# A change to a kernel

A Trainium2 kernel in raw Bass. Each change is traced through the code before it is run; then its result is given, and at the end why.

## The inputs

From the reference program:

~~~python
D_MODEL = 1024
BATCH = 1
SEQ = 512
DEPTH = 1
EPS = 1e-6
NEG_INF = -1e30
A_HEADS = 8
A_HEAD_DIM = 64
A_WIDTH = A_HEADS * A_HEAD_DIM
DILATED_PATTERNS = ((128, 1), (512, 4), (2048, 16))
A_BLOCK = 64
REL_BUCKETS = 32
REL_MAX_DISTANCE = 1024
B_HEADS = 8
B_Q_LORA = 256
B_KV_LORA = 128
B_QK_NOPE = 64
B_QK_ROPE = 32
B_V_DIM = 64
B_WIDTH = B_HEADS * B_V_DIM
ROPE_THETA = 10000.0
B_Q_BLOCK = 128
MIX_WIDTH = A_WIDTH + B_WIDTH
IN_PROJ_WIDTH = 3 * A_WIDTH + B_Q_LORA + B_KV_LORA + B_QK_ROPE
N_GROUPS = 4
EXPERTS_PER_GROUP = 8
N_EXPERTS = N_GROUPS * EXPERTS_PER_GROUP
TOP_K_IN_GROUP = 2
EXPERT_FF = 256
MOE_BLOCK = 128
HG_HEADS = 8
HG_DK = 128
HG_DV = D_MODEL // HG_HEADS
HG_DIM_K = HG_HEADS * HG_DK
HG_DIM_V = HG_HEADS * HG_DV
RET_HEADS = 4
RET_DK = 256
RET_DV = 256
RET_DIM_K = RET_HEADS * RET_DK
RET_DIM_V = RET_HEADS * RET_DV
ROPE_BASE = 10000.0
MAX_POS_OFFSET = 4096
CHUNK = 64
N_EXPERTS_2 = N_GROUPS * EXPERTS_PER_GROUP
TOP_K = 2
D_EXPERT = 512
def setup_inputs(seed=0):
    out = dict(first_inputs(seed))
    for name, value in second_inputs(seed + 1).items():
        if name != "x":
            out[name + "_2"] = value
    return out
def setup_inputs(seed=0):
    import zlib
    import numpy as np
    out = dict(_drawn_inputs(seed))
    spreads = {}
    factors = {'b_router_group': 4.236, 'b_router_expert': 5.145, 'b_group_2': 3.414}
    for name, (base, spread) in spreads.items():
        noise = np.random.default_rng([zlib.crc32(name.encode()), seed]).standard_normal(out[name].shape)
        drawn = base * np.exp(spread * noise) if base else spread * noise
        out[name] = __import__('jax').numpy.asarray(drawn.astype(out[name].dtype))
    for name, factor in factors.items():
        out[name] = (out[name] * factor).astype(out[name].dtype)
    return out
~~~

## The kernel

This version passes the check below. Parts that the changes do not touch are left out, as marked.

~~~python
from contextlib import ExitStack
import itertools
import numpy as np
import concourse.bass as bass
from concourse import mybir
F32 = mybir.dt.float32
I32 = mybir.dt.int32
ALU = mybir.AluOpType
ACT = mybir.ActivationFunctionType
AX_X = mybir.AxisListType.X
P = 128
SEQ = 512
NT = SEQ // P
D = 1024
KD = D // P
# ... lines 16 to 24 left out
REL_BUCKETS, REL_MAX = 32, 1024
B_HEADS, Q_LORA, KV_LORA, NOPE, ROPE, V_DIM = 8, 256, 128, 64, 32, 64
C_WIDTH = Q_LORA + KV_LORA + ROPE
PAIRS = A_HEADS // 2
G_HEADS = 8
LEVELS = 7
# ... lines 31 to 33 left out
HG_ORDER = (0, 4, 1, 2, 3)
# ... lines 35 to 55 left out
class Count:
    def __init__(self, sem):
        self.sem, self.base, self.n = sem, 0, 0
    def up(self, k=1):
        self.n += k
        return self.sem, k
    def now(self):
        return self.sem, self.base + self.n
    def loop(self, i, per_turn):
        self.start, self.per_turn = self.base + self.n, per_turn
        self.base, self.n = i * per_turn + self.start, 0
    def loop_end(self, turns):
        assert self.n == self.per_turn, (self.n, self.per_turn)
        self.base, self.n = 0, self.start + turns * self.per_turn
def bucket_table():
    rel = (SEQ - 1) - np.arange(2 * SEQ)
    half, exact = REL_BUCKETS // 2, REL_BUCKETS // 4
# ... lines 73 to 80 left out
def rope_tables():
    half = ROPE // 2
# ... lines 83 to 124 left out
def build(nc, A, out):
    ctx = ExitStack()
    with ctx:
# ... lines 128 to 131 left out
        bank = [ctx.enter_context(nc.psum_tensor(f"bank{b}", [P, 512], F32)) for b in range(8)]
# ... lines 133 to 136 left out
        hT = sb("hT", [P, KD, SEQ])
        gains = sb("gains", [P, 3, KD])
        stat = sb("stat", [P, 64])
        stream = sb("stream", [P, 96 * 256])
        work = sb("work", [P, 19 * 1024])
# ... lines 142 to 195 left out
        relb = work[0:REL_BUCKETS + 1, 6 * SEQ:6 * SEQ + A_HEADS]
# ... lines 197 to 199 left out
        g_row = stream[:, 23552:24576]
# ... lines 201 to 205 left out
        masks = sb("masks", [P, LEVELS, P], mybir.dt.uint8)
        masks_wide = stream[:, 8192:8192 + LEVELS * P].bitcast(I32)
        head_row = sb("head_row", [P, 6, G_HEADS])
        oTh, at = cut(0, G_HEADS, SEQ)
# ... lines 210 to 216 left out
        Q, at = cut(at, SEQ)
        F, at = cut(at, 2, SEQ)
        sig, at = cut(at, SEQ)
        sqr, at = cut(at, SEQ)
        root, at = cut(at, SEQ)
        gate, at = cut(at, SEQ)
        V, at = cut(at, NT, P)
# ... lines 224 to 237 left out
        rattn, at = cut(at, NT, SEQ)
        cosr, sinr, ang, turns_ = (stream[:, 20480 + n * SEQ:20480 + (n + 1) * SEQ] for n in range(4))
# ... lines 240 to 246 stand in the diff
        ln_row = [stream[:, 20480:21504], stream[:, 21504:22528]]
        quarter = lambda a: a.rearrange("p (k n) -> p k n", k=4)
        hT_part = {(a, b): hT[:, 4 * a:4 * a + 4, b * 256:b * 256 + 256] for a in range(2) for b in range(2)}
        hT_sum = [quarter(stream[:, a:a + D]) for a in (8192, 9216, 10240, 22528)]
        w_sum = [[quarter(stream[:, a + n * SEQ:a + n * SEQ + SEQ]) for n in range(4)] for a in (0, 2048, 4096)]
# ... lines 252 to 257 stand in the diff
        rates = sb("rates", [P, 1])
        lb_in, h_copy = sem("lb_in"), sem("h_copy")
        hg_in = [sem(f"hg_in{c}") for c in range(5)]
        lb_ready = sem("lb_ready")
        (hp_done, h_sig, h_F, h_V, h_q, h_gate, h_init, l_done, h_upd, h_base, h_far, h_av, h_sq, h_nm, h_var,
         h_root, h_fin, h_keys) = (sem(n) for n in ("hp_done h_sig h_F h_V h_q h_gate h_init l_done h_upd h_base h_far h_av"
# ... lines 264 to 277 left out
        dve_own, act_own, pool_own = Count(sem("dve_own")), Count(sem("act_own")), Count(sem("pool_own"))
        fills_ready, table_mm, table_ready = sem("fills_ready"), sem("table_mm"), sem("table_ready")
        normed, tr_done, hT_ready = (sem(n) for n in ("normed", "tr_done", "hT_ready"))
        var_ready, root_ready = sem("var_ready"), sem("root_ready")
        proj_done, q_ready, k_ready, v_ready = (sem(n) for n in ("proj_done", "q_ready", "k_ready", "v_ready"))
# ... lines 283 to 286 left out
        c_done, c_ready, c_root, cn_ready, ct_done, ct_ready = (
            sem(n) for n in ("c_done", "c_ready", "c_root", "cn_ready", "ct_done", "ct_ready"))
# ... lines 289 to 306 left out
        def attention_pe(pe):
            def project(p, c, part=0, parts=1):
                if c == 0:
                    pe.wait_ge(w_pair_in[p % 2], 48 * (p // 2) + 48)
                if p and part == 0:
                    pe.wait_ge((q_ready, k_ready, v_ready)[c], p)
# ... lines 313 to 325 left out
                if part == parts - 1:
                    last.then_inc(proj_done, 1)
            def scores(p, i):
                n = p * NT + i
                if i == 0:
                    pe.wait_ge(q_ready, queries_ready(p))
                    pe.wait_ge(k_ready, p + 1)
# ... lines 333 to 349 left out
            def sums(p):
                pe.wait_ge(sums_ready, 2 * p + 1)
                pe.wait_ge(o_ready, p)
                pe.wait_ge(v_ready, min(p + 2, PAIRS))
                if p >= PAIRS - 1:
                    pe.wait_ge(k_ready, min(p + 3, 2 * PAIRS))
# ... lines 356 to 371 left out
            def values(p, i):
                n = p * NT + i
                if i == 0:
                    pe.wait_ge(out_copied, p)
                    if is_a(p):
                        pe.wait_ge(v_ready, p + 1)
                    else:
                        pe.wait_ge(vb_ready, NT)
                pe.wait_ge(pt_ready, 2 * n + 2)
                for j in range(2):
                    col = (p % PAIRS) * P + j * A_DIM
                    last = pe.matmul(bank[4][64 * j:64 * j + 64, :], (vA if is_a(p) else vB)[:, i, col:col + A_DIM],
                                     PT[:, j, i % 2, :], start=i == 0, stop=i == NT - 1)
                last.then_inc(av_done, 1)
# ... lines 386 to 703 left out
        def attention_act(act):
# ... lines 705 to 723 left out
            def values(p):
                act.wait_ge(proj_done, 3 * p + 3)
                act.activation(vA[:, :, p * P:(p + 1) * P], bank[5][:, :].rearrange("p (a b) -> p a b", a=NT),
                               ACT.Copy).then_inc(v_ready, 1)
# ... lines 728 to 734 left out
            def second_exp(p, i):
                n = p * NT + i
                for j in range(2):
                    to = PT[:, j, i % 2, :]
# ... lines 739 to 851 left out
        def fold_dve(dve, s, i, gain, banks=None):
            for h in range(2):
                dve.wait_ge(tr_done, (s * NT + i) * 2 + h + 1)
                src = bank[banks[h] if banks else 4 + (i % 2) * 2 + h][:, :].rearrange("p (a b) -> p a b", a=NT)
# ... lines 856 to 990 left out
            def step(ins):
                ins.then_inc(*dve_own.up())
                dve.wait_ge(*dve_own.now())
# ... lines 994 to 1080 left out
            def step(ins):
                ins.then_inc(*dve_own.up())
                dve.wait_ge(*dve_own.now())
# ... lines 1084 to 1268 left out
        def experts_pe(pe, m):
            def pair(i, b, slots, y_free, tokens):
# ... lines 1271 to 1282 left out
                if not y_free:
                    pe.wait_ge(*after(first_in, m.past * 3 + 2))
# ... lines 1285 to 1290 left out
            def further(i, q, b):
                pe.wait_ge(m.xg_in[1 - b], q * 16 + 16)
                pe.sem_inc(passed, 1)
# ... lines 1294 to 1298 left out
        def experts_act(act, m):
            def pair(i, y_free):
# ... lines 1301 to 1309 left out
                act.activation(m.y[:, 0, :], bank[4][:, :], ACT.Copy).then_inc(m.y_ready, 1)
            turns(lambda i, b: pair(i, i > 0))
            spare(act, blocks_needed(act, m), lambda i, q, b: pair(i, True))
        def tokens_dve(dve, m, i, b, first_bank=0):
            dve.wait_ge(m.xt_done, i + 1)
            for half in range(2):
                src = bank[first_bank + half][:, :].rearrange("p (k t) -> p k t", k=4)
# ... lines 1317 to 1323 left out
        def lists_dve(dve, m):
            def step(ins):
                ins.then_inc(*dve_own.up())
                dve.wait_ge(*dve_own.now())
            dve.wait_ge(*after(numbered, m.past * 3 + 3))
            step(dve.tensor_copy(m.entry, bank[7][:, 0:BLOCKS]))
            step(dve.tensor_scalar(m.second, m.entry, float(SEQ), -float(SEQ), ALU.is_ge, ALU.mult))
            for h in range(2):
                half = slice(h * 64, h * 64 + 64)
                dve.tensor_tensor(m.index_f[half, 0:PAIRS_ALL], m.entry[half, h::2], m.second[half, h::2],
                                  ALU.add).then_inc(*dve_own.up())
                step(dve.tensor_scalar(m.index_f[half, PAIRS_ALL:], m.entry[half, :], 2.0, float(h), ALU.mult, ALU.add))
            dve.tensor_copy(m.index_i, m.index_f).then_inc(first_in[0], 1)
        def experts_dve(dve, m, scale_rows=lambda: None):
            def pair(i, y_free, tokens):
# ... lines 1339 to 1346 left out
                dve.tensor_copy(m.hT, bank[6][:, 0:m.ff].rearrange("p (c t) -> p c t", c=m.fc)).then_inc(m.ht_ready, 1)
# ... lines 1348 to 1357 left out
            def body(i, b):
                pair(i, i > 0, (lambda: tokens_dve(dve, m, i + 1, 1 - b)) if i < PAIRS_MAIN - 1 else lambda: None)
            def further(i, q, b):
                tokens_dve(dve, m, i, 1 - b)
                pair(i, True, lambda: None)
# ... lines 1363 to 1369 left out
        def view(start, *dims):
            one = work[:, start:start + 1]
            return bass.AP(one.tensor, one.offset, [list(one.ap[0])] + [list(d) for d in dims])
# ... lines 1373 to 1376 left out
        def all_halves(start, b, step):
            return view(start, (SEQ, 2), (2 * b, SEQ // (2 * b)), (step, b))
        tiles_diag = view(attn_at, (SEQ + P, NT), (1, P))
        pairs_off = view(attn_at + P, (2 * SEQ + 2 * P, 2), (SEQ - P, 2), (1, P))
        four_tiles = lambda b: b[:, :].rearrange("p (a t) -> p a t", a=NT)
        def hg_proj(pe, x, c, part, parts):
            if part == 0:
                pe.wait_ge(hg_in[c], x * 16 + 16)
            if c < 4:
                n = KD // parts
                for k in range(part * n, part * n + n):
                    last = pe.matmul(bank[4 + c % 2][:, :], w_hg[:, c, k, :], hT[:, k, :], start=k == 0, stop=k == KD - 1)
            else:
                n = NT // parts
                for i in range(part * n, part * n + n):
                    for k in range(KD):
                        last = pe.matmul(bank[6][:, i * P:(i + 1) * P], hT[:, k, i * P:(i + 1) * P], w_hg[:, c, k, :],
# ... lines 1394 to 1399 stand in the diff
            hg_proj(pe, 0, 1, 0, 1)
            pe.wait_ge(h_q, 1)
            hg_proj(pe, 0, 2, 0, 1)
            pe.wait_ge(h_F, 1)
            hg_proj(pe, 0, 3, 0, 1)
            def head(h, more):
# ... lines 1406 to 1413 stand in the diff
                    last = pe.matmul(bank[0][:, i * P:(i + 1) * P], ksum[:, i * P:(i + 1) * P], Q[:, i * P:(i + 1) * P],
# ... lines 1415 to 1421 stand in the diff
                    b = 1 << (n - 1)
                    if n == 2:
                        pe.wait_ge(h_base, h + 1)
                    pe.wait_ge(h_keys, h * LEVELS + n)
                    for i in range(NT):
                        last = pe.matmul(bank[n % 2][:, i * P:(i + 1) * P], keys[:, i * P:(i + 1) * P], both_queries(b, i),
# ... lines 1428 to 1446 stand in the diff
                        if n == 3:
                            pe.wait_ge(h_V, x)
                        ret_proj(pe, 0, (n + 1) // 2, (n + 1) % 2, 2)
                pe.wait_ge(h_upd, h * 8 + 7)
                for m, (a, t, arrays) in enumerate(((0, 1, (0, 2)), (1, 0, (3, 1)), (2, 3, (0, 2)), (3, 2, (3, 1)))):
                    last = pe.matmul(bank[0][:, m * P:(m + 1) * P], X[:, arrays[0], a * P:(a + 1) * P],
# ... lines 1453 to 1459 stand in the diff
                    last = pe.matmul(bank[1 + back][:, (a % 2) * 256:(a % 2 + 1) * 256], X[:, 3 * back, a * P:(a + 1) * P],
                                     X[:, 2 - back, (1 - back) * 256:(2 - back) * 256], start=True, stop=True)
                    if a % 2:
                        last.then_inc(l_done, 1)
                pe.wait_ge(h_copy, h * LEVELS + LEVELS)
                pe.wait_ge(h_far, h * 3 + 3)
                pe.wait_ge(h_V, h + 1)
                for a in range(NT):
# ... lines 1468 to 1474 stand in the diff
                head(h, True)
            head(G_HEADS - 1, False)
        def hg_act(act):
            act.wait_ge(lb_ready, 1)
            act.activation(head_row[:, 0, :], head_row[:, 4, :], ACT.Sigmoid).then_inc(lb_ready, 1)
# ... lines 1480 to 1505 stand in the diff
                    act.wait_ge(h_init, h + 1)
                else:
                    act.wait_ge(h_upd, h * 8 + n - 1)
                dst = keys.rearrange("p (m h b) -> p m h b", h=2, b=b)
# ... lines 1510 to 1525 stand in the diff
                    act.wait_ge(l_done, h * 11 + 10 + back)
                    act.activation(attnT[:, 2 * back:2 * back + 2, (1 - back) * 256:(2 - back) * 256],
                                   bank[1 + back][:, :].rearrange("p (a t) -> p a t", a=2), ACT.Copy).then_inc(h_far, 1)
# ... lines 1529 to 1542 stand in the diff
                dve.wait_ge(*dve_own.now())
            dve.wait_ge(lb_in, 80)
            step(dve.tensor_copy(cosr, sinr.bitcast(I32)))
# ... lines 1546 to 1549 left out
            for part in TWO_PI:
                step(dve.scalar_tensor_tensor(ang, turns_, -part, ang, ALU.mult, ALU.add))
# ... lines 1552 to 1554 left out
            step(dve.tensor_tensor(cosr, cosr, turns_, ALU.subtract))
            dve.tensor_scalar(cosr, cosr, PI_BELOW, -PI_BELOW, ALU.min, ALU.max).then_inc(ang_ready, 1)
        def rotate(dve, x, own, first, out, done, is_k):
            even, odd = bank[first], bank[first + 1]
            dve.wait_ge(rp_done, x * 7 + 2 + 2 * is_k)
            for o, (ce, co, op) in enumerate(((cosr, sinr, ALU.subtract), (sinr, cosr, ALU.add))):
# ... lines 1561 to 1568 left out
        def hg_dve(dve):
            dve.wait_ge(lb_in, 80)
            dve.tensor_tensor(head_row[:, 4, :], head_row[:, 5, :], head_row[:, 4, :], ALU.subtract).then_inc(lb_ready, 1)
# ... lines 1572 to 1583 stand in the diff
                dve.wait_ge(h_q, x + 1)
                dve.tensor_scalar(T, F, head_row[:, 1, bass.ds(x, 1)], head_row[:, 0, bass.ds(x, 1)], ALU.mult,
                                  ALU.add).then_inc(*own.up())
                dve.wait_ge(*own.now())
                dve.tensor_scalar(view(x_at, (3 * SEQ, 2), (1, SEQ)), T, -1.0, 1.0, ALU.mult, ALU.add).then_inc(*own.up())
                dve.tensor_tensor(X[:, 2, :], T[:, 0, :], Q, ALU.mult)
                dve.tensor_tensor(X[:, 1, :], T[:, 1, :], Q, ALU.mult)
# ... lines 1591 to 1599 stand in the diff
                    dve.wait_ge(l_done, h * 11 + n + 1)
                    if n >= 2:
# ... lines 1602 to 1607 left out
                    elif n <= LEVELS:
                        dve.wait_ge(h_copy, h * LEVELS + n - 1)
# ... lines 1610 to 1613 left out
                    if n <= LEVELS:
                        dve.copy_predicated(tiles_diag, masks[:, n - 1, :].unsqueeze(1).to_broadcast([P, NT, P]),
                                            four_tiles(bank[n % 2])).then_inc(h_copy, 1)
                        dve.wait_ge(h_upd, h * 8 + n)
# ... lines 1618 to 1628 stand in the diff
                    arrays(h + 1, own)
                else:
# ... lines 1631 to 1635 left out
                dve.tensor_tensor(sqr, bank[3][:, :], gate, ALU.mult).then_inc(*own.up())
                dve.wait_ge(h_root, h + 1)
                dve.reciprocal(root, root).then_inc(*own.up())
# ... lines 1639 to 1645 stand in the diff
            dve_own.loop_end(G_HEADS - 1)
            head(G_HEADS - 1, False, dve_own)
# ... lines 1648 to 1655 stand in the diff
                dve.wait_ge(*own.now())
            other = hT_part[b] if b else hT_sum[0 if n == 2 else 1]
            dve.tensor_tensor(hT_sum[(0, 2, 1, 3)[n]], hT_part[a], other, ALU.subtract).then_inc(*own.up())
        def weight_sums(dve, w, sums, own):
            dve.tensor_tensor(sums[2], w(0, 0), w(1, 0), ALU.subtract).then_inc(*own.up())
            dve.wait_ge(*own.now())
            dve.tensor_tensor(sums[0], w(1, 0), w(1, 1), ALU.add).then_inc(*own.up())
            dve.wait_ge(*own.now())
            dve.tensor_tensor(sums[1], sums[0], w(0, 0), ALU.subtract).then_inc(*own.up())
            dve.wait_ge(*own.now())
            dve.tensor_tensor(sums[3], w(0, 1), sums[1], ALU.subtract).then_inc(sums_of[0], 1)
# ... lines 1667 to 1670 left out
        def five_products(pe, w, sums, banks, t, third_free=None):
            one, two, three = (bank[b][:, 0:256] for b in banks)
            product(pe, one, w(0, 0), hT_part[0, 0])
            pe.wait_ge(*after(sums_of, t + 1))
            product(pe, two, sums[1], hT_sum[1])
            if third_free:
                pe.wait_ge(*third_free)
            product(pe, three, w(0, 1), hT_part[1, 0])
            pe.wait_ge(*after(part_copied, t + 1))
            product(pe, one, sums[0], hT_sum[0])
            pe.wait_ge(*after(part_added, t * 7 + 1))
            product(pe, two, sums[2], hT_sum[2])
        def two_products(pe, w, sums, banks, t):
            one, _, three = (bank[b][:, 0:256] for b in banks)
            pe.wait_ge(*after(part_added, t * 7 + 2))
            product(pe, three, w(1, 1), hT_sum[3])
            pe.wait_ge(*after(part_added, t * 7 + 3))
            product(pe, one, sums[3], hT_part[1, 1])
        def copy_first(act, banks, t, out):
            act.wait_ge(*after(part_done, t * 7 + 1))
            act.activation(out[:, 0, 0:256], bank[banks[0]][:, 0:256], ACT.Copy).then_inc(part_copied[0], 1)
        def add_parts(dve, banks, t, out, parts):
            blocks = [[out[:, o, h * 256:h * 256 + 256] for h in range(2)] for o in range(2)]
            (c00, c01), (c10, c11) = blocks
            done = (2, 3, 4, 5, 5, 6, 7)
            sums = ((halfway, c00, 1), (c00, c00, 2), (c01, halfway, 0), (c11, c01, 1), (c10, halfway, 1), (c10, c10, 2),
                    (c01, c01, 0))
            for n in parts:
                to, x, b = sums[n]
                dve.wait_ge(*after(part_done, t * 7 + done[n]))
                if n == 0:
                    dve.wait_ge(*after(part_copied, t + 1))
                dve.wait_ge(*after(part_added, t * 7 + n))
                dve.tensor_tensor(to, x, bank[banks[b]][:, 0:256], ALU.add).then_inc(part_added[0], 1)
        RET_BANKS = ((4, 5, 6), (7, 5, 6), (4, 5, 6))
# ... lines 1706 to 1710 left out
        def ret_proj(pe, x, n, part=0, parts=1):
# ... lines 1712 to 1725 left out
        def ret_pe(pe):
# ... lines 1727 to 1731 left out
            def values(x):
                pe.wait_ge(ret_in[3], x * 16 + 16)
                for i in range(NT):
                    if i == 0:
                        pe.wait_ge(*after(part_added, x * 21 - 1))
                    for k in range(KD):
                        last = pe.matmul(bank[6 + i // 2][:, (i % 2) * R_DIM:(i % 2 + 1) * R_DIM], hT[:, k, i * P:(i + 1) * P],
                                         w_ret[:, 3, k, :], start=k == 0, stop=k == KD - 1)
                last.then_inc(rp_done, 1)
            def head(h, more):
                x = h + 1
                first = lambda q, free=None: five_products(pe, ret_w(q), w_sum[q], RET_BANKS[q], h * 3 + q, free)
                second = lambda q: two_products(pe, ret_w(q), w_sum[q], RET_BANKS[q], h * 3 + q)
                if more:
                    pe.wait_ge(r_gate, x * 2)
                    pe.wait_ge(*after(part_added, h * 21))
# ... lines 1748 to 1755 left out
                if more:
                    second(0)
                    pe.wait_ge(ret_in[1], x * 16 + 16)
                    pe.wait_ge(*after(part_added, h * 21 + 6))
# ... lines 1760 to 1767 left out
                if more:
                    second(1)
                    pe.wait_ge(ret_in[2], x * 16 + 16)
                    pe.wait_ge(*after(part_added, h * 21 + 13))
# ... lines 1772 to 1782 left out
        def ret_act(act):
# ... lines 1784 to 1787 left out
            def values(x):
                act.wait_ge(rp_done, 7 + x)
                for v in range(2):
                    last = act.activation(rV[:, 2 * v:2 * v + 2, :], bank[6 + v][:, :].rearrange("p (a n) -> p a n", a=2), ACT.Copy)
                last.then_inc(r_V, 1)
# ... lines 1793 to 1817 left out
        def ret_dve(dve):
            dve.sem_inc(r_fin, 1)
            def gates(x, src):
                for v in range(2):
                    dve.wait_ge(r_sig, x * 2 + 1 + v)
                    dve.scalar_tensor_tensor(rgate[:, v, :], src(v), head_row[:, 3, bass.ds(x * 2 + v, 1)],
                                             rsq[:, v, :], ALU.mult, ALU.mult).then_inc(r_gate, 1)
            def sums(x, q, own):
# ... lines 1826 to 1900 left out
        def merge_pe(pe):
            pe.wait_ge(h_fin, G_HEADS)
            with pe.Fori(0, KD // 2) as i:
                for s in range(2):
                    pe.wait_ge(mrg_in[s], i * 64 + 64)
                    pe.wait_ge(m_ready, i * 2 + s + 1)
                    sums = [w_mrg[:, s, 1, 0:4, :]] + m_sum[s][1:]
# ... lines 1908 to 1931 left out
        def merge_dve(dve):
# ... lines 1933 to 1954 left out
            for i in range(NT):
                for n in (2 * i, 2 * i + 1):
                    dve.wait_ge(wo_done, 2 * NT + n + 1)
                    half = xres[:, i, (n % 2) * 512:(n % 2 + 1) * 512]
# ... lines 1959 to 2011 left out
        def _(sp):
# ... lines 2013 to 2053 left out
            sp.wait_ge(proj_done, 3)
# ... lines 2055 to 2057 left out
            sp.wait_ge(proj_done, 6)
# ... lines 2059 to 2092 left out
            def load_hg(h, c):
                sp.dma_start(w_hg[:, c, :, :], w_in2[:, :, bass.ds(h * P + HG_COLS[c], P)]).then_inc(hg_in[c], 16)
            def load_ret(h, c):
                sp.dma_start(w_ret[:, c, :, :], w_in2[:, :, bass.ds(h * R_DIM + R_COLS[c], R_DIM)]).then_inc(ret_in[c], 16)
            def load_decay(h):
                sp.dma_start(decay.unsqueeze(1), A["c_decay"][bass.ds(h, 1)].rearrange("a p n -> p a n")).then_inc(decay_in, 16)
            def load_merge(j, s):
                for c in range(2):
                    sp.dma_start(w_mrg[:, s, c, :, :], w_in2[:, :, bass.ds(j * P + M_COLS[c], P)]).then_inc(mrg_in[s], 16)
                for c, w in ((2, "w_branch_hg_2"), (3, "w_branch_ret_2")):
                    sp.dma_start(w_mrg[:, s, c, :, :], A[w].rearrange("(c p) n -> p c n", p=P)[:, :, bass.ds(j * P, P)]).then_inc(mrg_in[s], 16)
            col = lambda a: a.rearrange("a (h p) -> p (a h)", p=P)
            for r, g in ((2, "hg_norm_g_2"), (3, "ret_norm_g_2")):
                sp.dma_start(head_row[:, r, :], col(A[g]), allow_slow_non_contiguous=True).then_inc(lb_in, 16)
            sp.dma_start(head_row[:, 4:6, :].rearrange("p a h -> p (a h)"), col(A["hg_lb_logits_2"]),
# ... lines 2108 to 2111 left out
            for c in range(5):
                load_hg(0, c)
            sp.wait_ge(mixed, NT)
# ... lines 2115 to 2124 stand in the diff
            sp.dma_start(moe2.w_r[:, :, GROUPS:], A["w_router_2"].rearrange("(p k) n -> p k n", k=KD)).then_inc(r_in, 16)
            sp.dma_start(moe2.b_r, A["b_route_2"].partition_broadcast(P).rearrange("p a n -> p (a n)")).then_inc(r_in, 16)
# ... lines 2127 to 2129 left out
            sp.wait_ge(h_fin, G_HEADS)
# ... lines 2131 to 2136 left out
            with sp.Fori(0, R_HEADS - 2) as h:
                for c in range(3):
                    sp.wait_ge(*after(part_done, h * 21 + c * 7 + 7))
# ... lines 2140 to 2144 left out
            sp.wait_ge(*after(part_done, 7 * RET_PAIRS - 7))
            load_merge(0, 0)
            sp.wait_ge(*after(part_done, 7 * RET_PAIRS))
# ... lines 2148 to 2153 left out
            with sp.Fori(0, KD // 2 - 1) as i:
# ... lines 2155 to 2160 left out
            for i in range(NT):
                sp.wait_ge(*after(x_laid, i + 1))
# ... lines 2163 to 2167 left out
            for c, g in enumerate(("ln2_g_2", "ln2_b_2")):
# ... lines 2169 to 2176 left out
        def _(pe):
            pe.wait_ge(ident_in, 16)
            norm_pe(pe, 0, lambda i: xn[:, i % 2, :], xn_ready(0))
            pe.wait_ge(hT_ready, 2 * NT)
# ... lines 2181 to 2186 left out
            pe.wait_ge(hT_ready, 6 * NT)
# ... lines 2188 to 2194 left out
        @block.gpsimd
        def _(pool):
# ... lines 2197 to 2202 stand in the diff
        def _(act):
            act.wait_ge(fills_ready, 5)
            act.activation(rsum[:, 0, 0:1], ones[:, 0:1], ACT.Sqrt)
            for i in range(NT):
# ... lines 2207 to 2209 left out
                act.activation(stat[:, i:i + 1], stat[:, i:i + 1], ACT.Sqrt, scale=1.0 / D, bias=eps[:, 0:1]).then_inc(tile_root, 1)
# ... lines 2211 to 2214 left out
            for i in range(NT):
# ... lines 2216 to 2218 left out
                act.activation(stat[:, i:i + 1], stat[:, i:i + 1], ACT.Sqrt, scale=1.0 / D, bias=eps[:, 0:1]).then_inc(tile_root, 1)
# ... lines 2220 to 2225 left out
            for i in range(NT):
                root_tile_act(act, 5, i)
                act.wait_ge(ln_ready, i + 1)
                act.activation(moe2.x_wide[:, i], xres[:, i, :].rearrange("p (q k) -> p q k", k=KD), ACT.Copy).then_inc(x_laid[0], 1)
# ... lines 2230 to 2236 left out
        def _(dve):
# ... lines 2238 to 2264 left out
            for half in range(2):
                dve.wait_ge(table_mm, 1)
                dve.tensor_copy(table[:, half * SEQ:(half + 1) * SEQ], bank[half][0:A_HEADS, :]).then_inc(table_ready, 1)
                there = table_rev[:, (1 - half) * SEQ:(2 - half) * SEQ]
                dve.tensor_copy(bass.AP(there.tensor, there.offset + SEQ - 1, [list(there.ap[0]), [-1, SEQ]]),
                                bank[half][0:A_HEADS, :]).then_inc(table_ready, 1)
# ... lines 2271 to 2273 left out
            for i in range(NT):
                for n in (2 * i, 2 * i + 1):
                    dve.wait_ge(wo_done, n + 1)
                    half = xres[:, i, (n % 2) * 512:(n % 2 + 1) * 512]
                    dve.tensor_tensor(half, half, bank[out_bank[i][n % 2]][:, :], ALU.add).then_inc(x1_ready, 1)
# ... lines 2279 to 2296 left out
            for i in range(NT):
                dve.wait_ge(*after(result_in[i], 16))
# ... lines 2299 to 2302 left out
                dve.sem_inc(mixed, 1)
# ... lines 2304 to 2317 left out
            for i in range(NT):
                dve.wait_ge(*after(result_in[i], 32))
# ... lines 2320 to 2337 left out
    up = arrays.pop("w_q_up").reshape(Q_LORA, B_HEADS, NOPE + ROPE)
# ... lines 2339 to 2349 left out
~~~

## The check

Each version is built for the chip and then run in the instruction-level simulator with its race detector on. The run must end, and the outputs must be finite and agree with the reference within bounds. A version can fail by a data race, a semaphore race, a deadlock, NaN or inf, wrong values, a read of memory that it has not written, or a refusal by the build. The simulator fills memory that was never written with NaN and refuses most reads of bytes that still belong to an earlier tile.

## Change 1, to the kernel above

~~~diff
--- before.py
+++ after.py
@@ -240,7 +240,7 @@
         merged, at = cut(stage_at, KD, SEQ)
         msig, at = cut(at, 2, 2, SEQ)
         mtmp, at = cut(at, 2, 2, SEQ)
-        w_hg = stream[:, 6144:6144 + 5 * D].rearrange("p (c k n) -> p c k n", c=5, k=KD)
+        w_hg = stream[:, 0:5 * D].rearrange("p (c k n) -> p c k n", c=5, k=KD)
         w_ret = stream[:, 11264:11264 + 8 * D].rearrange("p (c k n) -> p c k n", c=4, k=KD)
         w_mrg = stream[:, 0:8 * D].rearrange("p (s c k n) -> p s c k n", s=2, c=4, k=KD)
         w_o2 = stream[:, 12288:12288 + 8 * D].rearrange("p (k n) -> p k n", k=KD)
@@ -252,6 +252,9 @@
         m_sum = [[None] + [quarter(stream[:, a:a + SEQ]) for a in (11264, 11776, 21504)],
                  [None] + [quarter(work[:, 16384 + a * SEQ:16384 + (a + 1) * SEQ]) for a in range(3)]]
         joint = [stream[:, a:a + D].rearrange("p (o n) -> p o n", o=2) for a in (6144, 7168)]
+        hg_sum = [[quarter(work[:, 4096 + pair * 2048 + n * SEQ:4096 + pair * 2048 + (n + 1) * SEQ]) for n in range(4)]
+                  for pair in range(2)]
+        hg_out = (F, joint[0])
         halfway = stream[:, 23552:23808]
         bn = sb("bn", [P, NT, 2, 6])
         mv = sb("mv", [P, NT, 2])
@@ -1394,6 +1397,43 @@
                                          start=k == 0, stop=k == KD - 1)
             if part == parts - 1:
                 last.then_inc(hp_done, 1)
+        def after(part, n):
+            return part[0], part[1] + n
+        HG_PAIRS = ((1, 2), (0, 3))
+        HG_ISSUE = ("A1", "A2", "A3", "A4", "A5", "B1", "B2", "A6", "A7", "B3", "B4", "B5", "B6", "B7")
+        HG_ADDS = ("A0", "A1", "A2", "A3", "A4", "A5", "B0", "A6", "B1", "B2", "B3", "B4", "B5", "B6")
+        HG_ADDS_AT = {1: ("A0",), 2: ("A1", "A2"), 3: ("A3", "A4"), 4: ("A5", "B0"), 5: ("A6", "B1", "B2"), 6: ("B3", "B4"),
+                      7: ("B5", "B6")}
+        HG_FILL = {0: ("A2",), 1: ("A3", "A4"), 2: ("A5", "B1"), 3: ("B2", "A6"), 4: ("A7", "B3"), 5: ("B4", "B5"), 6: ("B6", "B7")}
+        HG_BANKS = (4, 5, 7)
+        h_part, h_added, h_first, h_wsum, h_xsum = (proj_done, 3 * PAIRS), (q_ready, 3 * PAIRS), (k_ready, 2 * PAIRS), (v_ready, PAIRS), (c_done, NT)
+        def hg_w(pair):
+            return lambda n, half: w_hg[:, HG_PAIRS[pair][n], 4 * half:4 * half + 4, :]
+        def product_no(h, name):
+            return after(h_part, h * 14 + HG_ISSUE.index(name) + 1)
+        def added_no(h, name):
+            return after(h_added, h * 14 + 14 + HG_ADDS.index(name) + 1)
+        def hg_product(pe, h, name):
+            letter, n = name[0], int(name[1])
+            pair = "AB".index(letter)
+            w, sums = hg_w(pair), hg_sum[pair]
+            b, weight, x = ((0, lambda: w(0, 0), hT_part[0, 0]), (1, lambda: sums[1], hT_sum[1]), (2, lambda: w(0, 1), hT_part[1, 0]),
+                            (0, lambda: sums[0], hT_sum[0]), (1, lambda: sums[2], hT_sum[2]), (2, lambda: w(1, 1), hT_sum[3]),
+                            (0, lambda: sums[3], hT_part[1, 1]))[n - 1]
+            if n == 1:
+                pe.wait_ge(*added_no(h - 1, letter + "6"))
+                for c in HG_PAIRS[pair]:
+                    pe.wait_ge(hg_in[c], h * 16 + 32)
+            elif n == 2:
+                pe.wait_ge(*after(h_xsum, 1))
+                pe.wait_ge(*after(h_wsum, h * 2 + pair + 1))
+            elif n == 4:
+                pe.wait_ge(*after(h_first, h * 2 + pair + 1))
+            elif n >= 5:
+                pe.wait_ge(*added_no(h, letter + str(n - 5)))
+            for k in range(4):
+                last = pe.matmul(bank[HG_BANKS[b]][:, pair * 256:pair * 256 + 256], weight()[:, k, :], x[:, k, :], start=k == 0, stop=k == 3)
+            last.then_inc(h_part[0], 1)
         def hg_pe(pe):
             hg_proj(pe, 0, 0, 0, 1)
             hg_proj(pe, 0, 4, 0, 1)
@@ -1406,8 +1446,9 @@
                 x = h + 1
                 pe.wait_ge(h_F, x * 2)
                 if more:
-                    hg_proj(pe, x, 0, 0, 2)
+                    hg_product(pe, h, "A1")
                 else:
+                    pe.wait_ge(*added_no(G_HEADS - 2, "B6"))
                     ret_proj(pe, 0, 0, 0, 2)
                 pe.wait_ge(h_init, h + 1)
                 for i in range(NT):
@@ -1415,7 +1456,8 @@
                                      start=True, stop=True)
                 last.then_inc(l_done, 1)
                 if more:
-                    hg_proj(pe, x, 0, 1, 2)
+                    for name in HG_FILL[0]:
+                        hg_product(pe, h, name)
                 else:
                     ret_proj(pe, 0, 0, 1, 2)
                 for n in range(1, LEVELS + 1):
@@ -1428,19 +1470,13 @@
                                          start=True, stop=True)
                     last.then_inc(l_done, 1)
                     if more:
-                        c, part = HG_ORDER[(n + 1) // 2], (n + 1) % 2
-                        if n == 1:
+                        if n < LEVELS:
+                            for name in HG_FILL[n]:
+                                hg_product(pe, h, name)
+                        else:
                             pe.wait_ge(h_V, x)
-                        if n == 3:
-                            pe.wait_ge(h_gate, h + 1)
-                        if n == 5:
-                            pe.wait_ge(h_q, x + 1)
-                        if n == 7:
-                            pe.wait_ge(h_F, x * 2 + 1)
-                            hg_proj(pe, x, 3, 0, 4)
-                            hg_proj(pe, x, 3, 1, 4)
-                        else:
-                            hg_proj(pe, x, c, part, 2)
+                            hg_proj(pe, x, 4, 0, 4)
+                            hg_proj(pe, x, 4, 1, 4)
                     elif n < LEVELS:
                         if n == 1:
                             pe.wait_ge(h_gate, x)
@@ -1453,7 +1489,7 @@
                                      X[:, arrays[1], t * P:(t + 1) * P], start=True, stop=True)
                 last.then_inc(l_done, 1)
                 if more:
-                    hg_proj(pe, x, 3, 2, 4)
+                    hg_proj(pe, x, 4, 2, 4)
                 pe.wait_ge(h_upd, h * 8 + 8)
                 for a in range(NT):
                     back = a // 2
@@ -1468,7 +1504,7 @@
                     last = pe.matmul(bank[3][:, :], V[:, a, :], attnT[:, a, :], start=a == 0, stop=a == NT - 1)
                 last.then_inc(h_av, 1)
                 if more:
-                    hg_proj(pe, x, 3, 3, 4)
+                    hg_proj(pe, x, 4, 3, 4)
                 pe.wait_ge(h_sq, h + 1)
                 pe.matmul(bank[2][:, :], ones[:, :], sqr, start=True, stop=True).then_inc(h_nm, 1)
             with pe.Fori(0, G_HEADS - 1) as h:
@@ -1480,26 +1516,25 @@
             act.wait_ge(ang_ready, 1)
             act.activation(sinr, sinr, ACT.Sin)
             act.activation(cosr, cosr, ACT.Sin).then_inc(rot_ready, 1)
-            def sig_q(x, first):
-                if not first:
-                    act.wait_ge(h_gate, x)
-                act.wait_ge(hp_done, x * 5 + 1)
-                act.activation(sig, bank[4][:, :], ACT.Sigmoid).then_inc(h_sig, 1)
-            def sig_f(x, c):
-                act.wait_ge(hp_done, x * 5 + 3 + c)
+            def sig_q(x, src):
+                act.activation(sig, src, ACT.Sigmoid).then_inc(h_sig, 1)
+            def sig_gate(x, src):
+                act.wait_ge(h_q, x + 1)
+                act.activation(sig, src, ACT.Sigmoid).then_inc(h_sig, 1)
+            def values():
+                act.activation(V, four_tiles(bank[6]), ACT.Copy).then_inc(h_V, 1)
+            act.wait_ge(hp_done, 1)
+            sig_q(0, bank[4][:, :])
+            act.wait_ge(hp_done, 2)
+            values()
+            for c in range(2):
+                act.wait_ge(hp_done, 3 + c)
                 act.activation(F[:, c, :], bank[5 - c][:, :], ACT.Sigmoid).then_inc(h_F, 1)
-            def sig_gate(x):
-                act.wait_ge(h_q, x + 1)
-                act.wait_ge(hp_done, x * 5 + 5)
-                act.activation(sig, bank[5][:, :], ACT.Sigmoid).then_inc(h_sig, 1)
-            def values(x):
-                act.wait_ge(hp_done, x * 5 + 2)
-                act.activation(V, four_tiles(bank[6]), ACT.Copy).then_inc(h_V, 1)
-            sig_q(0, True)
-            values(0)
-            sig_f(0, 0)
-            sig_f(0, 1)
-            sig_gate(0)
+            act.wait_ge(hp_done, 5)
+            sig_gate(0, bank[5][:, :])
+            def first_product(h, pair):
+                act.wait_ge(*product_no(h, "AB"[pair] + "1"))
+                act.activation(hg_out[pair][:, 0, 0:256], bank[HG_BANKS[0]][:, pair * 256:pair * 256 + 256], ACT.Copy).then_inc(h_first[0], 1)
             def level_keys(h, n):
                 b = 1 << (n - 1)
                 if n == 1:
@@ -1510,16 +1545,21 @@
                 act.activation(dst, both_keys(b), ACT.Copy).then_inc(h_keys, 1)
             def head(h, more):
                 level_keys(h, 1)
+                if more:
+                    first_product(h, 0)
                 act.wait_ge(l_done, h * 11 + 1)
                 act.activation(tiles_diag, four_tiles(bank[0]), ACT.Copy).then_inc(h_base, 1)
-                if more:
-                    sig_q(h + 1, False)
                 for n in range(2, LEVELS + 1):
                     level_keys(h, n)
-                    if more and n == 5:
-                        sig_f(h + 1, 0)
+                    if more and n == 4:
+                        first_product(h, 1)
+                    if more and n == 6:
+                        act.wait_ge(*added_no(h, "A6"))
+                        act.activation(F, F, ACT.Sigmoid).then_inc(h_F, 2)
                 if more:
-                    sig_f(h + 1, 1)
+                    act.wait_ge(h_gate, h + 1)
+                    act.wait_ge(*added_no(h, "B6"))
+                    sig_q(h + 1, joint[0][:, 0, :])
                 act.wait_ge(l_done, h * 11 + 9)
                 act.activation(pairs_off, bank[0][:, :].rearrange("p (a b t) -> p a b t", a=2, b=2), ACT.Copy).then_inc(h_far, 1)
                 for back in range(2):
@@ -1529,14 +1569,30 @@
                 act.wait_ge(h_av, h + 1)
                 act.activation(sqr, bank[3][:, :], ACT.Square).then_inc(h_sq, 1)
                 if more:
-                    values(h + 1)
+                    act.wait_ge(hp_done, h + 6)
+                    values()
                 act.wait_ge(h_var, h + 1)
                 act.activation(root, root, ACT.Sqrt).then_inc(h_root, 1)
                 if more:
-                    sig_gate(h + 1)
+                    sig_gate(h + 1, joint[0][:, 1, :])
             with act.Fori(0, G_HEADS - 1) as h:
                 head(h, True)
             head(G_HEADS - 1, False)
+        def hg_pool(pool):
+            def step(own, out, a, b, op):
+                pool.tensor_tensor(out, a, b, op).then_inc(*own.up())
+                pool.wait_ge(*own.now())
+            with pool.Fori(0, G_HEADS - 1) as h:
+                pool_own.loop(h, 6)
+                for pair in range(2):
+                    w, sums = hg_w(pair), hg_sum[pair]
+                    for c in HG_PAIRS[pair]:
+                        pool.wait_ge(hg_in[c], h * 16 + 32)
+                    step(pool_own, sums[0], w(1, 0), w(1, 1), ALU.add)
+                    step(pool_own, sums[1], sums[0], w(0, 0), ALU.subtract)
+                    step(pool_own, sums[2], w(0, 0), w(1, 0), ALU.subtract)
+                    pool.tensor_tensor(sums[3], w(0, 1), sums[1], ALU.subtract).then_inc(h_wsum[0], 1)
+            pool_own.loop_end(G_HEADS - 1)
         def angles_dve(dve):
             def step(ins):
                 ins.then_inc(*dve_own.up())
@@ -1572,12 +1628,24 @@
             dve.wait_ge(lb_ready, 2)
             dve.tensor_scalar(head_row[:, 1, :], head_row[:, 0, :], -1.0, 1.0, ALU.mult, ALU.add).then_inc(*dve_own.up())
             dve.wait_ge(*dve_own.now())
-            def query(x):
+            def query(x, src):
                 dve.wait_ge(h_sig, x * 2 + 1)
-                dve.tensor_tensor(Q, bank[4][:, :], sig, ALU.mult).then_inc(h_q, 1)
-            def gates(x):
+                dve.tensor_tensor(Q, src, sig, ALU.mult).then_inc(h_q, 1)
+            def add_products(h, names):
+                for name in names:
+                    pair, n = "AB".index(name[0]), int(name[1])
+                    (c00, c01), (c10, c11) = ([hg_out[pair][:, o, t * 256:t * 256 + 256] for t in range(2)] for o in range(2))
+                    to, x, b = ((halfway, c00, 1), (c00, c00, 2), (c01, halfway, 0), (c11, c01, 1), (c10, halfway, 1),
+                                (c10, c10, 2), (c01, c01, 0))[n]
+                    dve.wait_ge(*product_no(h, name[0] + str((2, 3, 4, 5, 5, 6, 7)[n])))
+                    if n == 0:
+                        dve.wait_ge(*after(h_first, h * 2 + pair + 1))
+                    sem_, count = added_no(h, name)
+                    dve.wait_ge(sem_, count - 1)
+                    dve.tensor_tensor(to, x, bank[HG_BANKS[b]][:, pair * 256:pair * 256 + 256], ALU.add).then_inc(h_added[0], 1)
+            def gates(x, src):
                 dve.wait_ge(h_sig, x * 2 + 2)
-                dve.scalar_tensor_tensor(gate, bank[5][:, :], head_row[:, 2, bass.ds(x, 1)], sig, ALU.mult,
+                dve.scalar_tensor_tensor(gate, src, head_row[:, 2, bass.ds(x, 1)], sig, ALU.mult,
                                          ALU.mult).then_inc(h_gate, 1)
             def arrays(x, own):
                 dve.wait_ge(h_F, x * 2 + 2)
@@ -1591,9 +1659,16 @@
                 dve.wait_ge(*own.now())
                 dve.tensor_tensor(ksum, X[:, 0, :], X[:, 3, :], ALU.add).then_inc(h_init, 1)
             angles_dve(dve)
-            query(0)
+            dve.wait_ge(hT_ready, 6 * NT)
+            for n in range(4):
+                hT_sums(dve, n, dve_own)
+            dve.wait_ge(*dve_own.now())
+            dve.sem_inc(h_xsum[0], 1)
+            query(0, bank[4][:, :])
             arrays(0, dve_own)
-            gates(0)
+            gates(0, bank[5][:, :])
+            dve.wait_ge(h_gate, 1)
+            dve.sem_inc(h_added[0], 14)
             def head(h, more, own):
                 for n in range(1, LEVELS + 2):
                     b = 1 << (n - 1)
@@ -1618,11 +1693,10 @@
                         starts = view(t_at, (SEQ, 2), (2 * b, SEQ // (2 * b)))
                         dve.tensor_tensor(starts, starts, view(t_at + b, (SEQ, 2), (2 * b, SEQ // (2 * b))),
                                           ALU.mult).then_inc(*own.up())
-                    if n == 3 and more:
-                        query(h + 1)
-                    if 2 <= n <= 5 and not more:
-                        dve.wait_ge(hp_done, 5 * G_HEADS)
-                        hT_sums(dve, n - 2, own)
+                    if more and n <= LEVELS:
+                        add_products(h, HG_ADDS_AT[n])
+                if more:
+                    query(h + 1, joint[0][:, 0, :])
                 dve.wait_ge(h_upd, h * 8 + 8)
                 dve.wait_ge(l_done, h * 11 + 11)
                 if more:
@@ -1639,7 +1713,7 @@
                 dve.wait_ge(*own.now())
                 dve.tensor_tensor(oTh[:, bass.ds(h, 1), :], sqr.unsqueeze(1), root.unsqueeze(1), ALU.mult).then_inc(h_fin, 1)
                 if more:
-                    gates(h + 1)
+                    gates(h + 1, joint[0][:, 1, :])
             with dve.Fori(0, G_HEADS - 1) as h:
                 dve_own.loop(h, 4 + LEVELS)
                 head(h, True, dve_own)
@@ -1648,8 +1722,6 @@
         part_done, part_copied, part_added, sums_of = (s_done, 64), (exp_done, 64), (biased, 64), (added, 32)
         numbered, first_in, x_laid = (table_mm, 1), (table_ready, 4), (c_root, 1)
         result_in = [(toep_in, 16 + 32 * PAIRS), (toep_rev_in, 16 + 32 * PAIRS), (latent_in, 112), (list_zero, 32)]
-        def after(part, n):
-            return part[0], part[1] + n
         def hT_sums(dve, n, own):
             a, b = (((0, 1), (0, 0)), ((1, 1), (0, 1)), ((1, 1), None), ((1, 0), None))[n]
             if n >= 2:
@@ -2115,10 +2187,16 @@
             sp.dma_start(sinr.bitcast(I32), A["positions_2"].partition_broadcast(P).rearrange("p a n -> p (a n)")).then_inc(lb_in, 16)
             for c in range(4):
                 load_ret(0, c)
-            with sp.Fori(0, G_HEADS - 1) as h:
-                for n, c in enumerate(HG_ORDER):
-                    sp.wait_ge(hp_done, h * 5 + n + 1)
-                    load_hg(h + 1, c)
+            for n, c in enumerate(HG_ORDER):
+                sp.wait_ge(hp_done, n + 1)
+                load_hg(1, c)
+            with sp.Fori(0, G_HEADS - 2) as h:
+                for pair, last in ((0, "A7"), (1, "B7")):
+                    for c in HG_PAIRS[pair]:
+                        sp.wait_ge(*product_no(h, last))
+                        load_hg(h + 2, c)
+                sp.wait_ge(hp_done, h + 6)
+                load_hg(h + 2, 4)
             sp.dma_start(moe2.before, A["c_before"]).then_inc(route_in, 16)
             sp.dma_start(moe2.route, A["c_route"]).then_inc(route_in, 16)
             sp.dma_start(moe2.w_r[:, :, 0:GROUPS], A["w_group_2"].rearrange("(p k) n -> p k n", k=KD)).then_inc(r_in, 16)
@@ -2197,6 +2275,7 @@
             squares_pool(pool)
             route_pool(pool, moe1)
             experts_pool(pool, moe1)
+            hg_pool(pool)
             route_pool(pool, moe2)
             experts_pool(pool, moe2)
         @block.scalar
~~~

### Trace

1. The hunks in order.
- `w_hg` moves from stream 6144..11264 to 0..5120.
- `hg_sum` is added at work 4096..8192, and `hg_out = (F, joint[0])`; `joint[0]` is stream 6144..7168.
- Product tables and `hg_product` are added on banks 4, 5, 7, pair A in columns 0:256 and pair B in 256:512. The counters are `proj_done`, `q_ready`, `k_ready`, `v_ready` and `c_done` with bases.
- PE `head` issues products between levels; c=4 keeps `hg_proj` on bank 6.
- ACT gets `first_product`, one `Sigmoid` over `F` with `h_F` +2, and new sources for sig.
- Pool gets `hg_pool`.
- DVE gets `add_products`, early `hT_sums`, and `query`/`gates` with sources.
- `after` moves up. SP loads are rescheduled.

2. Is the seven-product algebra right? Pool writes S0=w10+w11, S1=S0-w00, S2=w00-w10, S3=w01-S1, the same four as `weight_sums`. `hT_sums` writes T0=x01-x00, T2=x11-x01, T1=x11-T0, T3=x10-T1. Then c00=P1+P3, halfway=P1+P2, c01=halfway+P4+P7, c11=halfway+P4+P5 and c10=halfway+P5+P6. `A3` reads c01 before `A6` adds P7. These expand to the four blocks. Pair A is c=1,2 into F[:,0] and F[:,1]; pair B is c=0,3 for query and gate. The values agree with the projections.

3. Load counts. `load_hg(0)` gives 16, `load_hg(1)` gives 32, and head h products wait `h * 16 + 32`. SP loads h+2 for h=0..5, so heads 2..7. Each pair's reload waits for its product 7, whose predecessors include product 2, which waited `h_wsum`; Pool reads and PE reads are therefore finished. Channel 4: `hp_done` is 5 after head 0 and h+6 after head h+1, matching `sp.wait_ge(hp_done, h + 6)` and ACT's wait. `hg_proj` waits x*16+16 with x=h+1, the same count.

4. Pool. `pool_own.loop(h, 6)`: three steps for each of two pairs make 6. Each dependent add has a wait, as the Trainium skill's GPSIMD page warns for cross-core reads; here the partitions also coincide. Operands are SBUF fp32, legal. Overwriting `hg_sum` for h=1 waits for `hg_in` 48, which follows A7 or B7 of h=0.

5. Counter starts. `added_no(-1, "A6")` is base+8, `added_no(-1, "B6")` is base+14. `dve.sem_inc(h_added[0], 14)` supplies both after `h_gate` 1. The first add waits base+14, and gives base+15. For h=6, B6 is base+112, the value the last head's PE waits for. The bases 3*PAIRS, 2*PAIRS, PAIRS and NT rest partly on lines left out.

6. Can the order deadlock? PE fill: 0:A2, 1:A3,A4, 2:A5,B1, 3:B2,A6, 4:A7,B3, 5:B4,B5, 6:B6,B7. DVE n=1 adds A0 (needs A2 and ACT's first copy), n=2 needs A3,A4, n=3 needs A5, which waits A0. n=4 needs A6, waiting A1, and B2 plus ACT's copy after level key 4, which needs only `h_upd` 3. n=5 needs A7 (waits A2), B3, B4. n=6 needs B5 (waits B0); n=7 needs B6,B7 (wait B1,B2). ACT at n=6 waits A6, added at n=5. No cycle appears in heads 0, 3 or 6. ACT's `sig_q` waits B6 and `h_gate` h+1, both available; DVE then gets its `h_sig`.

7. SBUF reuse. ACT writes F after `level_keys(h, 1)` waited `h_init` h+1, after DVE's read for T. `joint[0][:,0]` is rewritten at n=4, after the same `h_init`, which follows `query(h)`. `halfway` passes from A4 to B0 in DVE order with `count - 1` waits. `sig` is protected by `h_gate` and `h_q`. hT_sum at 8192..11264 no longer overlaps `w_hg`. Its fourth part, 22528..23552, lies beyond `turns_`. `w_sum` covers 0..6144 but `ret_dve` follows. Whether another user holds stream 0..5120 or work 4096..8192 earlier is decided in lines left out.

8. PSUM groups. Each product is four consecutive matmuls, `start=k == 0`, so no group stays open across another's start. The start clears bits, not data, so the other half's finished columns survive.

9. Does anything keep engines off one bank while the PE writes its other half? B1 goes to bank 4, columns 256:512. Its waits are `added_no(h - 1, "B6")` and `hg_in`, true early in the head. It is issued in fill 2 after A5, which waits only for A0. DVE at n=2 runs A1 and then A2, and A2 reads `bank[4][:, 0:256]` (product 4). A2's waits are product 4 and add count A1; B1 waits on neither A2 nor anything later. PE's level 2 matmuls release DVE by `l_done` h*11+3, and PE immediately runs A5, B1 while DVE performs its level 2 work and adds. So the B1 write and the A2 read are unordered, in the same bank and on all partitions.

10. The same question elsewhere. B2 writes bank 5's upper half in fill 3, waiting only `h_xsum` and `h_wsum`; DVE's A3 and A4 read bank 5's lower half at n=3. A7 writes bank 4's lower half after add A2, while ACT's `first_product(h, 1)` reads bank 4's upper half after key level 4, with no wait between. B3 writes bank 7 in fill 4 while DVE's A5 reads bank 7 at n=4; nothing makes B3 wait for A5. Four distinct pairs repeat in each of seven heads.

11. Do disjoint columns excuse this? The Trainium skill's PSUM page says that two engines touching one bank and quadrant at once collide even at disjoint columns, and that guarding must be by bank and quadrant. Columns are therefore no protection. The remaining PE prologue hand-overs (bank 4 by `h_F` 2, bank 5 by `h_gate` through `h_added`) are ordered.

12. Weighing. Algebra, counts, cycle freedom and SBUF hand-overs close on printed lines. What stays open is bank sharing between pairs A and B, first met in head 0 at B1 against A2, with B2 against A3/A4 following. The forecast is a PSUM bank conflict reported as a race. The residual uncertainty is whether the detector judges by bank or by bytes; judged by bytes the version would probably run through.

Verdict before the run: it fails with a data race (chance of passing: 40 in 100).

### Result

The version failed with a data race.

~~~text
PsumBankConflict: PSUM bank conflict (core 0): DVE READ(bank4) and the earlier PE WRITE(bank4) both use PSUM bank 4, partitions 0-31, and nothing orders them: the earlier instruction is PE instruction #1684 and engine DVE is only synchronized with PE instructions through #1676.
Prior Instruction I-4361 :  PE Matmult out=[dt.float32@bank4_set+256:[[512, 128], [1, 256]]] in=[dt.float32@hT_set+1536:[[4096, 128], [1, 256]], dt.float32@stream_set+384:[[24576, 128], [1, 128]]] start_tensor_calc=False stop_tensor_calc=True tile_size=(128, 128) tile_position=(0, 0)  update:S[proj_done]++1
Current Instruction I-10236 : DVE TensorTensor wait:S[q_ready]>=R[DVE_tmp_10233] out=[dt.float32@work_set+12544:[[19456, 128], [1, 256]]] in=[dt.float32@stream_set+23552:[[24576, 128], [1, 256]], dt.float32@bank4_set:[[512, 128], [1, 256]]] op=AluOpType.add  update:S[q_ready]++1
~~~

## Trying a fix

Step 9 found this: DVE I-10236, adding bank4 columns 0:256 to `halfway`, is add A2; PE #1684, writing bank4+256, is B1's last matmul. PE must wait for earlier readers bank by bank; step 10's pairs need the same, including ACT's copy before A7 and A6 before B4.

~~~diff
--- before.py
+++ after.py
@@ -1432,4 +1432,9 @@
             elif n >= 5:
                 pe.wait_ge(*added_no(h, letter + str(n - 5)))
+            bank_read = {"B1": "A2", "B2": "A4", "B3": "A5", "B4": "A6"}
+            if name in bank_read:
+                pe.wait_ge(*added_no(h, bank_read[name]))
+            if name == "A7":
+                pe.wait_ge(*after(h_first, h * 2 + 2))
             for k in range(4):
                 last = pe.matmul(bank[HG_BANKS[b]][:, pair * 256:pair * 256 + 256], weight()[:, k, :], x[:, k, :], start=k == 0, stop=k == 3)
~~~

Every write to banks 4, 5 and 7 now follows the last read of that bank by DVE or ACT. No cycle appears: B1, B2, B3 and B4 wait for adds of levels 2 to 5, whose level matmuls and products PE has already issued, and A7 waits for a copy that needs only B1 and level key 4. No counter total changes. Left open are SBUF overlaps and semaphore bases in left-out lines, which the early stop may have hidden. Chance of passing: 77 in 100.

The patched version passed the check.

The run confirms that the four waits and A7's wait order all readers and writers of banks 4, 5 and 7; it was not run on a chip. This cures the fault. It gives up overlap: B1 to B4 must wait for DVE's adds A2, A4, A5 and A6, and A7 for ACT's copy. The cause's "step 10's pairs need the same, including" stretches that step: A6 with B4 is not among its pairs. No wait was tested alone.

## Why change 1 failed

The rule, from the Trainium skill's PSUM page, is that two engines may not use one bank and quadrant unordered, disjoint columns included. Before the change, each projection of `hg_proj` took the whole of bank 4, 5 or 6, and PE's waits on `h_V`, `h_gate`, `h_q` and `h_F` handed the banks over. By that page an overlap harms a chip too, with error 1004, wrong reads or both; not run there.

The trace in hindsight. Step 9 decided it, naming exactly the reported pair, and step 11 gave the rule.

Step 10's "Four distinct pairs repeat" falls short. Steps 9 and 10 together name five (B1/A2, B2/A3, B2/A4, A7/ACT's copy, B3/A5), and B4 against add A6 is a sixth: B4 writes bank 4 in fill 5, waiting only for `h_first`, while DVE's A6 reads bank 4 at n=5.

The patched version keeps the shared banks and orders all six, B2's two by the one wait for A4. The message settles step 12's doubt: the detector judges by bank and partitions, not bytes. Step 5's counter bases and step 7's earlier users of the moved buffers rested on left-out lines, so step 12's "close on printed lines" says too much for counts and SBUF hand-overs; the patched version keeps both the bases and the buffers, and it passed.

To carry over. When two interleaved product streams are packed into column halves of the same PSUM banks, check each PE write to one half against every DVE and ACT access to the other half, and DVE's accesses against ACT's, reads included. Two engines' accesses to one bank and quadrant need an order, given by a wait or by a chain of waits; otherwise they need separate banks or quadrants.
